# A change to a kernel

A Trainium2 kernel in raw Bass. Each change is traced through the code before it is run; then its result is given, and at the end why.

## The inputs

From the reference program:

~~~python
D_MODEL = 1024
BATCH = 1
SEQ = 1024
DEPTH = 1
DEC_BATCH = 1
DEC_SEQ = 1024
PAST_LEN = 128
GRID_W = 64
D_ATTN = D_MODEL // 2
HEAD_DIM = 64
N_Q_HEADS = D_ATTN // HEAD_DIM
N_KV_HEADS = 2
Q_PER_KV = N_Q_HEADS // N_KV_HEADS
KV_WIDTH = N_KV_HEADS * HEAD_DIM
Q_BLOCK = 128
ROPE_THETA = 10000.0
ROPE_SECTION = HEAD_DIM // 2
QK_EPS = 1e-6
D_LRU = D_MODEL - D_ATTN
N_LRU_HEADS = 8
LRU_HEAD_DIM = D_LRU // N_LRU_HEADS
CONV_WIDTH = 4
CONV_LEFT = CONV_WIDTH // 2
LRU_C = 8.0
D_MIX = D_ATTN + D_LRU
D_IN_PROJ = D_ATTN + 2 * KV_WIDTH + 2 * D_LRU
N_GROUPS = 4
EXPERTS_PER_GROUP = 4
N_EXPERTS = N_GROUPS * EXPERTS_PER_GROUP
TOP_K = 2
D_EXPERT = 256
LN_EPS = 1e-5
DEEPNORM_ALPHA = (2.0 * DEPTH) ** 0.25
DEEPNORM_BETA = (8.0 * DEPTH) ** -0.25
kernel_name = 'hymba_rglru_axial_gqa_hmoe_encoder'
~~~

The reference program's inputs, by name, type and shape:

~~~text
x_prompt: float32 [1, 1024, 1024]
x_sample: float32 [1, 1024, 1024]
ln_in_g: float32 [1024]
ln_in_b: float32 [1024]
w_in: float32 [1, 1024, 1792]
conv_w: float32 [1, 4, 512]
conv_b: float32 [1, 512]
lru_wa: float32 [1, 2, 8, 64, 64]
lru_ba: float32 [1, 2, 8, 64]
lru_wx: float32 [1, 2, 8, 64, 64]
lru_bx: float32 [1, 2, 8, 64]
lru_lambda: float32 [1, 2, 512]
q_norm_g: float32 [1, 64]
k_norm_g: float32 [1, 64]
attn_out_g: float32 [1, 512]
lru_out_g: float32 [1, 512]
w_out: float32 [1, 1024, 1024]
ln1_g: float32 [1, 1024]
ln1_b: float32 [1, 1024]
router_wg: float32 [1, 1024, 4]
router_bg: float32 [1, 4]
router_we: float32 [1, 1024, 4, 4]
router_be: float32 [1, 4, 4]
exp_w1: float32 [1, 16, 1024, 256]
exp_w3: float32 [1, 16, 1024, 256]
exp_w2: float32 [1, 16, 256, 1024]
ln2_g: float32 [1, 1024]
ln2_b: float32 [1, 1024]
~~~

## The kernel

This version passes the check below. Parts that the changes do not touch are left out, as marked.

~~~python
# ... lines 1 to 4 stand in the diff
F32 = mybir.dt.float32
BF16 = mybir.dt.bfloat16
F16 = mybir.dt.float16
F32R = mybir.dt.float32r
I32 = mybir.dt.int32
U32 = mybir.dt.uint32
ALU = mybir.AluOpType
ACT = mybir.ActivationFunctionType
AX = mybir.AxisListType.X
P = 128
D = 1024
# ... lines 16 to 18 left out
T = SEQS * SEQ
NT = T // P
# ... lines 21 to 38 left out
NE = G * E_IN_G
DE = 256
# ... lines 41 to 45 left out
MT = 2 * NT + NE
SLOTS = MT * P
LN_EPS = 1e-5
QK_EPS = 1e-6
LRU_C = 8.0
ALPHA = 2.0 ** 0.25
# ... lines 52 to 54 left out
class Chain:
    def __init__(self, eng, sem, done=0):
        self.eng, self.sem, self.done, self.n = eng, sem, done, 0
    def __call__(self, ins):
        self.n += 1
        ins.then_inc(self.sem, 1)
        self.eng.wait_ge(self.sem, self.done + self.n)
def rsqrt(dve, link, x, y, t, wide=False):
    rsqrt_guess(dve, link, x, y, t)
    rsqrt_steps(dve, link, x, y, t, wide)
# ... lines 65 to 68 left out
def rsqrt_steps(dve, link, x, y, t, wide=False):
    for _ in range(NEWTON):
        if x.shape[-1] == 1 and not wide:
# ... lines 72 to 82 left out
def build(nc, x, ln_in_g, ln_in_b, w_in, conv_w, conv_b, lru_wa, lru_ba, lru_wx, lru_bx, lru_lambda,
# ... lines 84 to 90 left out
    sum_dram = nc.dram_tensor("sum_dram", (T + P, D), F32, kind="Internal").ap()
# ... lines 92 to 94 left out
    with ExitStack() as whole, ExitStack() as to_routing:
        sb = lambda n, s, d=F32: whole.enter_context(nc.sbuf_tensor(n, s, d))
        of_stage, give_back = whole.enter_context(semaphores(nc))
# ... lines 98 to 100 left out
        with ExitStack() as kept:
# ... lines 102 to 153 left out
            late = lambda n, s: to_routing.enter_context(nc.sbuf_tensor("l_" + n, s, F32, side="right"))
            s_last = late("s_tile1", [P, DW])
            h1 = late("h1_tile", [P, D])
            gain, shift = late("ln1_g_b", [P, D]), late("ln1_b_b", [P, D])
            mv, rr = late("mv1", [P, 2]), late("rstds", [P, 2])
            last_shift = late("last_shift", [P, 1])
            h1_stored = sem("h1_stored")
            attend(nc, sem, lambda: (give_back('a_'), give_back('b_')), q_t, q_in, w_out, out_g, wo_hi_early, wo_lo_early, ln1_g, ln1_b, router_bg, router_be, r_w, w_r, ident, k_hi, k_lo, v_all, lru_dram, lru_sums, h_dram, q_dram, h1_dram, sum_dram,
                   logits, s_last, h1, gain, shift, mv, rr, last_shift, h1_stored)
        sb = lambda n, s, d=F32: whole.enter_context(nc.sbuf_tensor(n, s, d))
# ... lines 164 to 169 left out
        with ExitStack() as kept:
# ... lines 171 to 176 left out
            with ExitStack() as room:
# ... lines 178 to 181 left out
                tiles, hot_tile = r("tiles", [P, MT, 2 * NT], F16), r("hot_tile", [P, MT, 2 * NT], F16)
# ... lines 183 to 196 left out
        def sem(name):
            own.append(nc.alloc_semaphore(prefix + name))
            return own[-1]
# ... lines 200 to 208 left out
def project_xy(nc, sem, y_stored, x, ln_g, ln_b, w_in, ident, identr, xc_dram, y_dram, k_hi, k_lo, v_all, wq_raw, wq_hi, raw, wq_lo,
               spare, h_dram, ht_hi_dram, ht_lo_dram, lru_vectors, lru_rows, quarter_decay, nhalf_decay,
               router, r_w, w_r, ln_rows):
    with ExitStack() as ctx:
        sb = lambda n, s, d=F32: ctx.enter_context(nc.sbuf_tensor(n, s, d))
        ps = lambda n, s, d=F32: ctx.enter_context(nc.psum_tensor(n, s, d))
        NF = 2 * FT
        NB = 4
        BW = NF * P // NB
# ... lines 218 to 220 left out
        g_b, b_b = ln_rows
# ... lines 222 to 235 left out
        def small(*shape):
# ... lines 237 to 241 left out
        stats = small(2, 12)
        mv = small(2, 2)
        ln1_cols = small(2, KD)
        var, tmp, rstd, shift = [small(2) for n in range(4)]
# ... lines 246 to 254 left out
        x_in = [sem(f"x_tile_loaded{j}") for j in range(2)]
        dve_link = sem("dve_link_a")
        stats_done = sem("stats_done")
        xn_done = sem("normalised")
# ... lines 259 to 281 left out
        def _(sp):
            w_rows = w_in[0].rearrange("(k p) n -> p k n", p=P)[:, :, QKVW:QKVW + NF * P]
            def load_tile(t):
                sp.dma_start(xt[t % 2], x[t * P:(t + 1) * P, :]).then_inc(x_in[t % 2], 16)
            for t in range(2):
                load_tile(t)
            for b in range(NB):
                if b == 0:
                    sp.dma_start(g_b[:], row(ln_g, D)).then_inc(ln_sem, 16)
                    sp.dma_start(b_b[:], row(ln_b, D)).then_inc(ln_sem, 16)
# ... lines 292 to 323 left out
        def _(pe):
# ... lines 325 to 333 left out
            def project(c, f):
# ... lines 335 to 341 left out
                cols = slice(f * P, (f + 1) * P)
# ... lines 343 to 353 left out
        def _(act):
            def split(b):
                cols = slice(b * BW, (b + 1) * BW)
                act.wait_ge(w_in_sem[b], 16)
                act.activation(w_hi[:, :, cols], raw[:, :, cols], ACT.Copy).then_inc(hi_made, 1)
            def normalise(c):
                act.wait_ge(stats_done, c)
                for j in range(2):
                    act.activation(xt[j], xt[j], ACT.Identity, bias=shift[:, j:j + 1], scale=rstd[:, j:j + 1])\
                       .then_inc(xn_done, 1)
# ... lines 364 to 374 left out
            def store_turned(c):
                u = c % 2
                tiles = lambda dram: dram[2 * c:2 * c + 2].rearrange("j p n -> p j n")
                halves = lambda v: v[:, u, :].bitcast(F32).rearrange("p (j n) -> p j n", j=2)
                act.wait_ge(hi_done, 2 * c + 2)
                act.dma_start(tiles(ht_hi_dram), halves(k_hi)).then_inc(t_stored[u], 16)
                act.wait_ge(lo_done, 2 * c + 2)
                act.dma_start(tiles(ht_lo_dram), halves(k_lo)).then_inc(t_stored[u], 16)
# ... lines 383 to 461 left out
        def _(dve):
# ... lines 463 to 465 left out
            def split(f):
                cols = slice(f * P, (f + 1) * P)
# ... lines 468 to 470 left out
            def norms(c):
                for j in range(2):
                    dve.wait_ge(x_in[j], 16 * c + 16)
# ... lines 474 to 479 left out
                if c >= 2:
                    dve.wait_ge(xn_done, 2 * c - 2)
                link(dve.tensor_scalar(var[:], mv[:, :, 1], LN_EPS, None, ALU.add))
                rsqrt(dve, link, var[:], rstd[:], tmp[:])
                if c:
                    dve.scalar_tensor_tensor(shift[:], mv[:, :, 0], -1.0, rstd[:], ALU.mult, ALU.mult)\
                       .then_inc(stats_done, 1)
            def whole_norm():
                dve.wait_ge(ln_sem, 32)
                for t in range(2):
                    dve.scalar_tensor_tensor(ht[t], xt[t], mv[:, t, 0:1], g_b[:], ALU.subtract, ALU.mult).then_inc(hg_done, 1)
                    dve.wait_ge(hg_done, t + 1)
                    dve.scalar_tensor_tensor(ht[t], ht[t], rstd[:, t:t + 1], b_b[:], ALU.mult, ALU.add).then_inc(h_done, 1)
            def gain(c):
                for j in range(2):
                    t = 2 * c + j
                    dve.wait_ge(xn_done, t - 1)
                    dve.wait_ge(h_stored[j], 16 * c)
                    dve.wait_ge(tr_done, t - 1)
                    dve.tensor_tensor(ht[j], xt[j], g_b[:], ALU.mult).then_inc(hg_done, 1)
# ... lines 500 to 598 left out
def qkv_lru(nc, sem, clear_old, xy_stored, raw, w_hi, w_lo, spare, q_g, k_g, rope, ident, identr, ht_hi_dram, ht_lo_dram, k_hi, k_lo, v_all, q_dram,
            lru_wa, lru_wx, xc_dram, y_dram, lru_dram, gb, quarter_decay, nhalf_decay, lru_sums, w_out, r_w, w_r, h_dram,
            small_rooms, q_ahead, q_in, gains, out_g, wo_hi, wo_lo):
    with ExitStack() as ctx:
        sb = lambda n, s, d=F32: ctx.enter_context(nc.sbuf_tensor(n, s, d))
        ps = lambda n, s, d=F32: ctx.enter_context(nc.psum_tensor(n, s, d))
        SUMS = 800
        UNITS = [(s, f) for s in range(SEQS) for f in range(FT)]
        NU = len(UNITS)
        TILES = [NT - 1, NT - 2] + list(range(NT - 2))
        turned_last = lambda t: [v[:, 1, :].rearrange("p (j k n) -> p j k n", j=2, k=KD)[:, t % 2] for v in (k_hi, k_lo)]
        GROUPS = [[0]] + [[2 * g - 1, 2 * g] for g in range(1, NU)] + [[NT - 1]]
        NG = 4
        GH = 2 * NG
        hr, k_st, g_b, (ss, ms, tmp, rs) = small_rooms
# ... lines 614 to 675 left out
        x_in = [sem(f"lru_x_loaded{j}") for j in range(2)]
# ... lines 677 to 682 left out
        root_done = sem("root_done")
# ... lines 684 to 703 left out
        def _(sp):
# ... lines 705 to 728 left out
            rows = w_out[0].rearrange("(k p) n -> p k n", p=P)
# ... lines 730 to 785 left out
        def _(pe):
            def sums(n, out, first=SUMS):
                pe.wait_ge(ones_made, 1)
                pe.wait_ge(squared, n + 1)
                for c in range(TPS):
                    last = pe.matmul(out[:, first + c:first + c + 1], r[n % 2][:, 1, c * P:(c + 1) * P], ones[:, 0:1],
                                     start=True, stop=True)
                return last
# ... lines 794 to 891 left out
        def _(act):
# ... lines 893 to 911 left out
            def split(t):
# ... lines 913 to 916 left out
                rows = by_head(rt[u])
# ... lines 918 to 927 left out
            def evict_k(t):
# ... lines 929 to 932 left out
                cols = slice(TILES[t] * P, (TILES[t] + 1) * P)
# ... lines 934 to 952 left out
            def gate_tanhs(n, pair):
# ... lines 954 to 962 left out
                for b in (2 * pair, 2 * pair + 1):
                    act.wait_ge(gates_done, GH * n + b + 1)
                    act.activation(dst[:, d, b % 2 * 512:(b % 2 + 1) * 512], gp[b % 2][:], ACT.Tanh,
                                   bias=gb[:, 2 * d + of_input, f:f + 1], scale=0.5).then_inc(sig_done, 1)
            def decays(n):
# ... lines 968 to 976 left out
                for d in range(2):
                    nhalf = nhalf_decay[:, d, f:f + 1]
                    act.activation(a[:, d], a[:, d], ACT.Exp, bias=nhalf, scale=nhalf).then_inc(da_done, 1)
            def root(n):
# ... lines 981 to 1128 left out
        def _(pool):
# ... lines 1130 to 1136 left out
            for kind in range(2):
                gain = g_b[:, kind:kind + 1, :]
# ... lines 1139 to 1159 left out
            def split(t):
                u = t % 2
                rows = by_head(rt[u])
# ... lines 1163 to 1175 left out
def attend(nc, sem, clear_old, q_t, q_in, w_out, out_g, w_hi_early, w_lo_early, ln_g, ln_b, router_bg, router_be, r_w, w_r, ident,
           k_hi, k_lo, v_all, lru_dram, lru_sums, h_dram, q_dram, h1_dram, sum_dram, logits,
           s_last, h1, g_b, b_b, mv, rr, last_shift, h1_stored):
    with ExitStack() as ctx:
        sb = lambda n, s, d=F32: ctx.enter_context(nc.sbuf_tensor("d_" + n, s, d))
        ps = lambda n, s, d=F32: ctx.enter_context(nc.psum_tensor("d_" + n, s, d))
# ... lines 1182 to 1194 left out
        var = sb("vars", [P, 2])
# ... lines 1196 to 1220 left out
        tmp = sb("tmp_a", [P, 2])
        hb = sb("h_tile", [P, DW])
        stats = sb("stats1", [P, 12])
# ... lines 1224 to 1261 left out
        stats_done = sem("ln1_half_stats_done")
        ln_done = sem("ln1_stats_done")
        xn_done = sem("ln1_normalised")
# ... lines 1265 to 1509 left out
        def _(dve):
            dve.memset(ones[:], 1.0).then_inc(ones_made, 1)
            dve.memset(var[:], 1.0).then_inc(ones_made, 1)
# ... lines 1513 to 1560 left out
            def add_parts(t, u, i):
# ... lines 1562 to 1566 left out
                dve.reciprocal(rinv[:, pair], rsum[:, u, pair]).then_inc(rinv_done, 1)
# ... lines 1568 to 1580 left out
            def half_stats(t, half):
                dve.nop(nofuse=True)
                dve.bn_stats(stats[:, 6 * half:6 * half + 6], s_t[t][:, 512 * half:512 * half + 512]).then_inc(stats_done, 1)
            def norm_start(link, t, post, late):
                if late:
                    dve.wait_ge(stats_done, 2 * (t - 1))
# ... lines 1587 to 1592 left out
                if late:
                    dve.wait_ge(xn_done, t - 1)
                some = slice(0 if post else 1, 2)
                rsqrt_guess(dve, link, var[:, some], rr[:, some], tmp[:, some])
            def norm_end(link, t, post, late):
                some = slice(0 if post else 1, 2)
                rsqrt_steps(dve, link, var[:, some], rr[:, some], tmp[:, some], wide=True)
                if late:
                    dve.tensor_scalar(shift1[:], mv[:, 0:1], rr[:, 1:2], -1.0, ALU.mult, ALU.mult).then_inc(ln_done, 1)
# ... lines 1602 to 1620 left out
            def aux(t, u, h, post, late):
# ... lines 1622 to 1646 left out
                if h == 5 and late:
                    dve.wait_ge(ln_done, t - 1)
# ... lines 1649 to 1669 left out
            dve.wait_ge(ln_done, t - 1)
# ... lines 1671 to 1676 left out
            for cut in range(3):
                dve.wait_ge(attn_proj, cut + 1)
                add_attn(0, cut, last_out[3 + cut]).then_inc(sum_made, 1)
                if cut:
# ... lines 1681 to 1683 left out
                    dve.bn_stats(stats[:, 6 * half:6 * half + 6], s[:, halves[half]]).then_inc(last_stats, 1)
            dve.wait_ge(last_stats, 2)
            dve.nop(nofuse=True)
            dve.wait_ge(xn_done, t)
# ... lines 1688 to 1693 left out
        def _(pool):
            def affine(t, u):
                pool.wait_ge(xn_done, t + 2)
                pool.wait_ge(h1_stored, 32 * t + 32)
                for half in range(2):
                    part = slice(half * 512, (half + 1) * 512)
                    pool.tensor_tensor(h1[:, part], s_t[u][:, part], g_b[:, part], ALU.mult).then_inc(hg_done, 1)
# ... lines 1701 to 1717 left out
def route(nc, sem, logits, lists, tile_expert, split_next, before_last, last_tile, h1_dram, sum_dram,
          exp_w1, exp_w3, exp_w2, up_w, down_w, last_rows, h1_stored, ix, xg, gathered, room, banks,
          w_in, up_hi_made, down_hi_made, tables_done, while_listed, sb):
    lanes, hot_lane, tiles, hot_tile, picked = room
# ... lines 1722 to 1742 left out
    both = sb("both", [P, NT, NE], BF16)
# ... lines 1744 to 1800 left out
    spread = sem("numbers_spread")
# ... lines 1802 to 1804 left out
    rows, g_b, b_b, row_shift, rr = last_rows
    rows_normal = sem("last_rows_normalised")
    def on_pool(pool):
        link = Chain(pool, pool_link)
# ... lines 1809 to 1813 left out
        link(pool.affine_select(out=tri_f[:], in_=tri_f[:], compare_op=ALU.is_gt, fill=-1.0, base=0,
                                pattern=[[1, P]], channel_multiplier=-1))
# ... lines 1816 to 1832 left out
        pool.tensor_tensor(rows[:, 0:D], rows[:, 0:D], b_b[:], ALU.add).then_inc(last_h1, 2)
# ... lines 1834 to 1841 left out
        pool.wait_ge(h1_stored, 32 * NT + 32)
# ... lines 1843 to 1849 left out
    def on_sp(sp):
        load_expert(sp, exp_w1, exp_w3, exp_w2, up_w[0], down_w[0], 0, 0, w_in[0])
        sp.wait_ge(last_h1, 2)
        for dst in (h1_dram, sum_dram):
            sp.dma_start(dst[T - P:T, 0:D], last_rows[0][:, 0:D]).then_inc(h1_stored, 16)
        load_expert(sp, exp_w1, exp_w3, exp_w2, up_w[0], down_w[0], 1, 1, w_in[1])
    def on_act(act):
        act.activation(rows[:, 0:D], rows[:, 0:D], ACT.Identity, bias=row_shift[:], scale=rr[:, 1:2]).then_inc(rows_normal, 1)
# ... lines 1858 to 1860 left out
        act.activation(lanes[:], lane_f[:].unsqueeze(2).broadcast_to([P, P, PAIRS]), ACT.Copy).then_inc(spread, 1)
        act.wait_ge(gap_done, 1)
        act.activation(x2[:], gap[:], ACT.Exp).then_inc(x2_done, 1)
        act.activation(tiles[:], tile_f[:].unsqueeze(2).broadcast_to([P, MT, PAIRS]), ACT.Copy).then_inc(spread, 1)
# ... lines 1865 to 1870 left out
    def on_dve(dve):
        link = Chain(dve, dve_link)
# ... lines 1873 to 1903 left out
        dve.reciprocal(m2[:], m1[:]).then_inc(weights_ready, 1)
# ... lines 1905 to 1925 left out
        dve.wait_ge(spread, 2)
        NP = PAIRS // PARTS
        for n in range(PARTS):
            some = slice(n * NP, (n + 1) * NP)
            link(dve.tensor_tensor(hot_tile[:, :, some], part[:, 1, some].unsqueeze(1).broadcast_to([P, MT, NP]),
                                   tiles[:, :, some], ALU.is_equal))
# ... lines 1932 to 1938 left out
        link(dve.scalar_tensor_tensor(past[:], tiles[:, :, 0:NE], float(P), upto[:].unsqueeze(1).broadcast_to([P, MT, NE]),
# ... lines 1940 to 1954 left out
        evens = tiles[:, :, 0].rearrange("p (n u) -> p n u", u=2)[:, :, 0]
# ... lines 1956 to 1980 left out
def experts(nc, sem, logits, exp_w1, exp_w3, exp_w2, up_w, down_w, ident, lists, tile_expert, split_next, before_last, last_tile,
            h1_dram, sum_dram, ix, xg, last_rows, h1_stored, room, sum_rows, rows_in, norm_rows, ln_g, ln_b, out):
    with ExitStack() as ctx:
        sb = lambda n, s, d=F32: ctx.enter_context(nc.sbuf_tensor("e_" + n, s, d))
        ps = lambda n, s, d=F32: ctx.enter_context(nc.psum_tensor("e_" + n, s, d))
        scratch = ctx.enter_context(ExitStack())
        HALF = KD // 2
        UP_PARTS = 4
# ... lines 1989 to 1993 left out
        t_all = ps("t_ps", [P, KD, P])
        t_ps = [t_all[:, c * HALF:(c + 1) * HALF] for c in range(2)]
        y_all = ps("y_ps", [P, D])
        y_ps = [y_all[:, c * 512:(c + 1) * 512] for c in range(2)]
        a_ps = ps("a_ps", [P, 2 * DE])
        h_ps = ps("h_ps", [P, KE, P])
        go = sem("go")
        ix_done = sem("index_ready")
        x_in = [sem(f"rows_gathered{u}") for u in range(2)]
# ... lines 2003 to 2013 left out
        xl_done = [sem(f"xt_lo_done{c}") for c in range(2)]
# ... lines 2015 to 2021 left out
        yt_done = [sem(f"yt_done{c}") for c in range(2)]
        gate_done = sem("gate_ready")
        own_done = sem("own_gate_taken")
        y_added = sem("y_added")
        banks = (y_ps[0][:, 0:NE * NT], y_ps[1][:, 0:NE * NT], a_ps[:], h_ps[:].rearrange("p k n -> p (k n)")[:, 0:MT])
        route_pool, route_sp, route_act, route_dve, route_pe = route(
            nc, sem, logits, lists, tile_expert, split_next, before_last, last_tile, h1_dram, sum_dram, exp_w1, exp_w3, exp_w2,
            up_w, down_w, last_rows, h1_stored, ix, xg, x_in, room, banks, w_in, up_hi_made, down_hi_made, tables_done, lambda dve: first_tile_free(dve),
            lambda n, s, d=F32: scratch.enter_context(nc.sbuf_tensor("r_" + n, s, d)))
        scratch.close()
        own_gate = [sb(f"own_gate{u}", [P, 1]) for u in range(2)]
        xt_hi = [sb(f"xt_hi{u}", [P, KD, P], F32R) for u in range(2)]
        xt_lo = [sb(f"xt_lo{u}", [P, KD, P], F32R) for u in range(2)]
        sg = sb("sg", [P, DE])
        hid = sb("hid", [P, DE])
        ht_hi = sb("ht_hi", [P, KE, P], F32R)
        ht_lo = sb("ht_lo", [P, KE, P], F32R)
        sx = [sb(f"sx{u}", [P, 1], U32) for u in range(2)]
        gate = [sb(f"gate{u}", [P, 1]) for u in range(2)]
        yt = [sb(f"yt{u}", [P, D]) for u in range(2)]
        silu_ready = sb("silu_ready", [P, 1])
        norm_pool, norm_sp_rows, norm_sp, norm_act, norm_dve, norm_pe = last_norm(
            nc, sem, ln_g, ln_b, sum_dram, out, sum_rows, rows_in, norm_rows,
            (t_all[:].rearrange("p k n -> p (k n)"), y_all[:]), (h1_stored, xl_done, yt_done), sb, ps)
        block = ctx.enter_context(nc.Block())
        def buffer(w, e, rows):
            return w[:, bass.ds(e % 2, 1), rows, :].rearrange("p o k n -> p (o k) n")
        def expert_of(eng, j):
            return eng.value_load(tile_expert[0:1, bass.ds(j, 1)], min_val=0, max_val=NE - 1)
        def to_split(eng, j):
            return eng.value_load(split_next[0:1, bass.ds(j, 1)], min_val=0, max_val=NE - 1)
        up_lo_parts = ((up_lo_made, UP_PARTS - 1), (up_lo_pool, 1))
        down_lo_parts = ((down_lo_made, DOWN_PARTS - 1), (down_lo_pool, 1))
        lo_parts = up_lo_parts + down_lo_parts
        def make_up_lo(eng, e, i, made):
            rows = slice(i * (KD // UP_PARTS), (i + 1) * (KD // UP_PARTS))
            eng.wait_ge(up_hi_made, UP_PARTS * e + i + 1)
            eng.nop(nofuse=True)
            eng.tensor_tensor(buffer(up_lo, e, rows), buffer(up_raw, e, rows), buffer(up_hi, e, rows).bitcast(F32),
                              ALU.subtract).then_inc(made, 1)
        def make_down_lo(eng, e, k, made):
            row_k = slice(k, k + 1)
            eng.wait_ge(down_hi_made, DOWN_PARTS * e + k + 1)
            eng.nop(nofuse=True)
            eng.tensor_tensor(buffer(down_lo, e, row_k), buffer(down_raw, e, row_k),
                              buffer(down_hi, e, row_k).bitcast(F32), ALU.subtract).then_inc(made, 1)
        def run_tiles(eng, begin, ahead, split_first, up, turn, down, turn_hid, split_rest, last_down=None, turned_first=None,
                      keep=None):
            def tile(j, u, is_first=False):
                begin(j, u)
                e = to_split(eng, j) if split_first or split_rest else None
                if split_first:
                    with eng.If(e > 0):
# ... lines 2075 to 2083 left out
                if split_rest:
                    with eng.If(e > 0):
                        split_rest(e)
            eng.wait_ge(tables_done, 1)
            last = eng.value_load(last_tile[0:1, 0:1], min_val=NE - 1, max_val=MT - 1)
            last_expert = expert_of(eng, last) if last_down else None
# ... lines 2090 to 2095 left out
            def pair(n, then=None):
                with eng.If(last > 2 * n):
# ... lines 2098 to 2102 left out
            with eng.Fori(1, MT // 4) as n:
                pair(2 * n, lambda: pair(2 * n + 1))
            if keep:
                keep(last, 1, eng.value_load(before_last[0:1, 0:1], min_val=NE - 2, max_val=MT - 2))
# ... lines 2107 to 2113 left out
        def first_tile_free(dve):
# ... lines 2115 to 2117 left out
            for c in range(2):
                dve.sem_inc(xl_done[c], 1)
# ... lines 2120 to 2142 left out
        def _(pool):
            def ahead(j, u):
                pool.wait_ge(ix_done, j + 1)
                pool.nop(nofuse=True)
                pool.indirect_dma_start(xg[u][:], None, h1_dram, bass.IndirectOffsetOnAxis(ix[u][:, 0:1], 0))\
                    .then_inc(x_in[u], 16)
# ... lines 2149 to 2151 left out
            def down(j, u):
                pool.wait_ge(gate_done, j + 1)
                pool.nop(nofuse=True)
                pool.wait_ge(yt_done[0], j + 2)
                pool.nop(nofuse=True)
                pool.wait_ge(yt_done[1], j + 2)
# ... lines 2158 to 2160 left out
                pool.indirect_dma_start(sum_dram, bass.IndirectOffsetOnAxis(sx[u][:, 0:1], 0), yt[u][:], None,
# ... lines 2162 to 2167 left out
            pool.wait_ge(x_in[1], 8 * last + 24)
            pool.nop(nofuse=True)
            pool.wait_ge(x_in[0], 8 * last + 40)
            pool.nop(nofuse=True)
        @block.tensor
        def _(pe):
            def turn(j, u):
                pe.wait_ge(x_in[u], 8 * (j - u) + 16)
                for c in range(2):
                    pe.wait_ge(xl_done[c], j + 1)
# ... lines 2178 to 2181 left out
            def up(j, u):
# ... lines 2183 to 2185 left out
                for k in range(KD):
# ... lines 2187 to 2191 left out
                    if k % HALF == 0:
                        pe.wait_ge(xl_done[k // HALF], j + 2)
                    w = [buffer(part, e, slice(k, k + 1)).rearrange("p o n -> p (o n)") for part in (up_hi, up_lo)]
                    last = three_pass(pe, a_ps[:], (xt_hi[u][:, k, :], xt_lo[u][:, k, :]), w, k == 0, k == KD - 1)
# ... lines 2196 to 2207 left out
            def down_with(j, u, e):
# ... lines 2209 to 2211 left out
                for c in range(2):
                    pe.wait_ge(yt_done[c], j + 1)
                    for k in range(KE):
                        w = [buffer(part, e, slice(k, k + 1)).rearrange("p o n -> p (o n)")[:, c * 512:(c + 1) * 512]
# ... lines 2216 to 2222 left out
        def _(act):
            act.sem_inc(go, 1)
            for c in range(2):
                act.sem_inc(yt_done[c], 1)
            def split_up(e, parts):
                for i in parts:
                    rows = slice(i * (KD // UP_PARTS), (i + 1) * (KD // UP_PARTS))
                    act.wait_ge(go, 1)
                    act.activation(buffer(up_hi, e, rows), buffer(up_raw, e, rows), ACT.Copy).then_inc(up_hi_made, 1)
# ... lines 2232 to 2234 left out
            def split_rest(e):
                for k in range(DOWN_PARTS):
                    act.wait_ge(go, 1)
                    act.activation(buffer(down_hi, e, slice(k, k + 1)), buffer(down_raw, e, slice(k, k + 1)), ACT.Copy)\
# ... lines 2239 to 2242 left out
            def up(j, u):
                act.wait_ge(a_done, j + 2)
                act.wait_ge(hid_done, j + 1)
                act.activation(sg[:], a_ps[:, 0:DE], ACT.Silu).then_inc(sg_done, 1)
# ... lines 2247 to 2250 left out
            def down(j, u):
                act.wait_ge(gate_done, j + 1)
                for c in range(2):
                    act.wait_ge(y_done[c], j + 1)
                    act.activation(yt[u][:, c * 512:(c + 1) * 512], y_ps[c], ACT.Copy, scale=gate[u][:, 0:1])\
                       .then_inc(yt_done[c], 1)
# ... lines 2257 to 2264 left out
        def _(dve):
            def index(j, u):
                dve.nop(nofuse=True)
                dve.tensor_copy(ix[u][:], lists[:, bass.ds(j, 1)]).then_inc(ix_done, 1)
            def ahead(j, u):
                dve.wait_ge(t_done[1], j - 1)
                dve.wait_ge(own_done, j - 1)
                index(j, u)
# ... lines 2273 to 2280 left out
            def up(j, u):
                dve.wait_ge(sg_done, j + 1)
                dve.tensor_tensor(hid[:], sg[:], a_ps[:, DE:2 * DE], ALU.mult).then_inc(hid_done, 1)
            def turn(j, u):
                for c in range(2):
                    part = slice(c * HALF, (c + 1) * HALF)
                    dve.wait_ge(xh_done[c], j + 1)
                    dve.tensor_tensor(xt_lo[u][:, part], t_ps[c], xt_hi[u][:, part].bitcast(F32), ALU.subtract)\
                       .then_inc(xl_done[c], 1)
# ... lines 2290 to 2292 left out
                dve.tensor_copy(own_gate[u][:], xg[u][:, bass.ds(e + D, 1)]).then_inc(own_done, 1)
# ... lines 2294 to 2296 left out
            def keep(j, u, landed=None):
                need(dve, y_added, 16 * (j - 1 if landed is None else landed))
                dve.nop(nofuse=True)
                dve.tensor_copy(gate[u][:], own_gate[u][:])
                dve.nop(nofuse=True)
                dve.tensor_copy(sx[u][:], lists[:, bass.ds(j, 1)]).then_inc(gate_done, 1)
            def rest_of_first():
                make_up_lo(dve, 0, UP_POOL, up_lo_pool)
                make_down_lo(dve, 0, 0, down_lo_made)
                make_down_lo(dve, 0, 1, down_lo_pool)
            route_dve(dve)
            split_first(0)
# ... lines 2309 to 2347 stand in the diff
    xn_done = sem("rows_normalised")
    xg_done = sem("row_gain_done")
    o_done = sem("rows_done")
    own_gain = sem("dve_row_gain_done")
    own_done = sem("dve_rows_done")
    total_done = sem("total_done")
# ... lines 2354 to 2381 stand in the diff
        pe.wait_ge(consts, 2)
        pe.wait_ge(rows_in, 32)
        for n, (row, taken, behind) in enumerate(((g_row, xl_done, 3), (b_row, yt_done, 2))):
            for half, cols in enumerate(HALVES):
# ... lines 2386 to 2476 stand in the diff
            if n:
                act.wait_ge(sums_done, n)
            act.activation(junk, x[t], ACT.Copy, accum_out=total[g][:, i:i + 1]).then_inc(total_done, 1)
            act.wait_ge(total_done, n + 1)
            act.activation(less_mean[g][:, i:i + 1], total[g][:, i:i + 1], ACT.Copy, scale=-1.0 / D).then_inc(mean_done, 1)
            act.wait_ge(mean_done, n + 1)
            act.activation(junk, x[t], ACT.Square, bias=less_mean[g][:, i:i + 1],
# ... lines 2484 to 2490 stand in the diff
        act.activation(warm[:], eps[:], ACT.Sqrt)
        for n, kept in enumerate((g_b, b_b)):
            for half, cols in enumerate(HALVES):
# ... lines 2494 to 2530 stand in the diff
          "router_we", "router_be", "exp_w1", "exp_w3", "exp_w2", "ln2_g", "ln2_b"]
def rope_table():
    import numpy as np
    grid_w, theta, half = 64, 10000.0, HD // 4
    inv_freq = (theta ** (-np.arange(half, dtype=np.float32) / half)).astype(np.float32)
    pos = np.arange(SEQ)
    tab = np.zeros((P, TPS, 2, 2, 2, half), np.float32)
    for sec, where in enumerate((pos // grid_w, pos % grid_w)):
        ang = where.astype(np.float32)[:, None] * inv_freq
        cos = np.cos(ang).reshape(TPS, P, half).transpose(1, 0, 2)
# ... lines 2541 to 2545 left out
def kernel(**inputs):
    import numpy as np
    import concourse.bacc as bacc
    from concourse.bass_utils import run_bass_kernel_spmd
# ... lines 2550 to 2559 left out
~~~

## The check

Each version is built for the chip and then run in the instruction-level simulator with its race detector on. The run must end, and the outputs must be finite and agree with the reference within bounds. A version can fail by a data race, a semaphore race, a deadlock, NaN or inf, wrong values, a read of memory that it has not written, or a refusal by the build. The simulator fills memory that was never written with NaN and refuses most reads of bytes that still belong to an earlier tile.

## Change 1, to the kernel above

~~~diff
--- before.py
+++ after.py
@@ -1,4 +1,5 @@
 import math
+from collections import Counter
 from contextlib import ExitStack, contextmanager
 import concourse.bass as bass
 from concourse import mybir
@@ -2309,39 +2310,41 @@
             run_tiles(dve, skip, ahead, split_first, up, turn, skip, turn_hid, split_rest, turned_first=rest_of_first, keep=keep)
             norm_dve(dve)
 def last_norm(nc, sem, ln_g, ln_b, sum_dram, out, x, x_in, rows, wide, ended, sb, ps):
-    SIZES = (2, 2, 4, 4, 2, 2)
+    SIZES = (2, 2, 4, 4, 4)
     GT = max(SIZES)
     FIRSTS = [sum(SIZES[:g]) for g in range(len(SIZES))]
     NG = len(SIZES)
-    POOL_GAIN = (0, 1, 2, 4)
-    DVE_ALL = (3, 6, 9, 11, 14, 15)
-    ACT_SUMS = (3, 5)
-    SUMMED = [t for g in ACT_SUMS for t in range(FIRSTS[g], FIRSTS[g] + SIZES[g])]
-    ON_ACT = (0, 1, 2, 4, 5, 7, 12, 13, 8, 10)
-    SHARED = [t for t in ON_ACT if t not in POOL_GAIN]
-    STORES = (0, 3, 1, 2, 6, 4, 5, 7, 12, 9, 13, 11, 8, 14, 10, 15)
+    ACT_SUMS = (1, 4)
+    LOADS = (1, 0, 9, 3, 8, 11, 10, 2, 4, 12, 14, 5, 7, 15, 6, 13)
+    STORES = (0, 3, 1, 2, 10, 8, 9, 6, 7, 4, 11, 14, 5, 13, 12, 15)
+    ORDER = (0, 1, 3, 2, 4)
+    MEASURED = (1, 0, 9, 8, 11, 10, 4, 7, 5, 6)
+    SUMMED = (3, 2, 12, 14, 13, 15)
+    NORMALISED = (0, 1, 10, 9, 11, 5, 4, 13, 12, 15)
+    POOL_GAIN = (0, 1, 10, 9, 11, 5)
+    POOL_DONE = (0, 1, 10, 9, 11, 5, 12)
+    DVE_GAIN = (4, 13, 12, 15)
+    OWN_GAIN = (3, 2, 8, 14, 6, 7)
+    DVE_DONE = (3, 2, 8, 6, 7, 4, 14, 13, 15)
     g_row, b_row, g_b, b_b, junk = rows
     h1_stored, xl_done, yt_done = ended
     ones = sb("c_ones", [1, P])
     eps = sb("c_eps", [P, 1])
     warm = sb("c_warm", [P, 1])
-    stats = [sb(f"c_stats{j}", [P, GT, 12]) for j in range(2)]
-    root = [sb(f"c_root{g}", [P, GT]) for g in range(NG)]
-    small = [ps(f"c_small{j}", [P, 8, GT]) for j in range(2)]
-    mv = [s[:, 0:2, :].rearrange("p m n -> p (m n)").rearrange("p (n m) -> p n m", m=2) for s in small]
-    nhalf, tmp = [[s[:, m, :] for s in small] for m in (2, 3)]
-    guess = sb("c_guess", [P, GT])
-    rstd = [sb(f"c_rstd{g}", [P, GT]) for g in range(NG)]
-    shift = [sb(f"c_shift{g}", [P, GT]) for g in range(NG)]
-    less_mean = [sb(f"c_less_mean{g}", [P, GT]) for g in range(NG)]
-    total = [sb(f"c_total{g}", [P, GT]) for g in range(NG)]
-    spread_sum = [sb(f"c_spread_sum{g}", [P, GT]) for g in range(NG)]
+    stats = [None if g in ACT_SUMS else sb(f"c_stats{g}", [P, GT, 12]) for g in range(NG)]
+    small = ps("c_small", [P, NG, 4, GT])
+    mv = [small[:, g, 0:2, :].rearrange("p m n -> p (m n)").rearrange("p (n m) -> p n m", m=2) for g in range(NG)]
+    nhalf, tmp = [[small[:, g, m, :] for g in range(NG)] for m in (2, 3)]
+    root, guess, rstd, shift, less_mean, total, spread_sum = [
+        [sb(f"c_{n}{g}", [P, GT]) for g in range(NG)]
+        for n in ("root", "guess", "rstd", "shift", "less_mean", "total", "spread_sum")]
     rows_in = sem("norm_rows_loaded")
     consts = sem("norm_constants_made")
     spread = sem("norm_rows_spread")
     kept_done = sem("norm_rows_in_sbuf")
     pool_gain = sem("pool_gain_done")
     link_done = sem("norm_dve_link")
+    stats_done = sem("row_stats_done")
     mv_done = sem("mean_var_done")
     root_done = sem("norm_root_done")
     ln_done = sem("norm_stats_done")
@@ -2354,28 +2357,32 @@
     mean_done = sem("less_mean_done")
     sums_done = sem("row_sums_done")
     stored = sem("stored")
-    NORMS = (0, 1, 2, 4, 3, 5)
-    FROM_STATS = [g for g in NORMS if g not in ACT_SUMS]
     HALVES = [slice(512 * half, 512 * half + 512) for half in range(2)]
     def place(t):
         g = max(g for g in range(NG) if FIRSTS[g] <= t)
         return g, t - FIRSTS[g]
+    def measured(eng, g):
+        tiles = range(FIRSTS[g], FIRSTS[g] + SIZES[g])
+        if g in ACT_SUMS:
+            eng.wait_ge(sums_done, max(SUMMED.index(t) for t in tiles) + 1)
+        else:
+            eng.wait_ge(mv_done, max(MEASURED.index(t) for t in tiles) + 1)
     def on_sp_rows(sp):
         sp.wait_ge(h1_stored, 32 * NT + 32)
         for dst, src in ((g_row, ln_g), (b_row, ln_b)):
             sp.dma_start(dst, src.rearrange("(o n) -> o n", o=1)).then_inc(rows_in, 16)
     def on_sp(sp):
-        for t in range(NT):
+        for t in LOADS:
             sp.dma_start(x[t], sum_dram[t * P:(t + 1) * P, :]).then_inc(x_in[t], 16)
         for t in STORES[:-1]:
-            if t in DVE_ALL:
-                sp.wait_ge(own_done, DVE_ALL.index(t) + 1)
+            if t in DVE_DONE:
+                sp.wait_ge(own_done, DVE_DONE.index(t) + 1)
             else:
-                sp.wait_ge(o_done, ON_ACT.index(t) + 1)
+                sp.wait_ge(o_done, POOL_DONE.index(t) + 1)
             sp.dma_start(out[t * P:(t + 1) * P, :], x[t]).then_inc(stored, 16)
         t = STORES[-1]
         for half, cols in enumerate(HALVES):
-            sp.wait_ge(own_done, len(DVE_ALL) + half)
+            sp.wait_ge(own_done, len(DVE_DONE) + half)
             sp.dma_start(out[t * P:(t + 1) * P, cols], x[t][:, cols]).then_inc(stored, 16)
         sp.wait_ge(stored, 16 * NT + 16)
     def on_pe(pe, last):
@@ -2386,91 +2393,160 @@
                 pe.wait_ge(taken[half], last + behind)
                 pe.matmul(wide[n][:, cols], ones[:], row[:, cols], start=True, stop=True).then_inc(spread, 1)
     def on_dve(dve):
-        link = Chain(dve, link_done)
-        def moments(t):
+        links = Counter()
+        guess_at, half_at, tmp_at, rstd_at = {}, {}, {}, {}
+        def linked(ins):
+            links["done"] += 1
+            ins.then_inc(link_done, 1)
+            return links["done"]
+        def stats_of(t):
             g, i = place(t)
-            j = NORMS.index(g) % 2
             dve.wait_ge(x_in[t], 16)
             for half, cols in enumerate(HALVES):
-                last = dve.bn_stats(stats[j][:, i, 6 * half:6 * half + 6], x[t][:, cols])
-            if i == SIZES[g] - 1:
-                link(last)
-                for i in range(SIZES[g]):
-                    last = dve.bn_aggr(mv[j][:, i], stats[j][:, i])
-                last.then_inc(mv_done, 1)
-        def norm(g):
-            j, n = NORMS.index(g) % 2, SIZES[g]
-            mean, var = mv[j][:, 0:n, 0], mv[j][:, 0:n, 1]
-            dve.wait_ge(root_done, NORMS.index(g) + 1)
-            link(dve.reciprocal(guess[:, 0:n], root[g][:, 0:n]))
+                last = dve.bn_stats(stats[g][:, i, 6 * half:6 * half + 6], x[t][:, cols])
+            last.then_inc(stats_done, 1)
+        def mean_var(t):
+            g, i = place(t)
+            dve.wait_ge(stats_done, MEASURED.index(t) + 1)
+            dve.bn_aggr(mv[g][:, i], stats[g][:, i]).then_inc(mv_done, 1)
+        def halve(g):
+            n = SIZES[g]
+            measured(dve, g)
             if g in ACT_SUMS:
-                link(dve.tensor_scalar(nhalf[j][:, 0:n], spread_sum[g][:, 0:n], -0.5 / D, -0.5 * LN_EPS / ALPHA ** 2,
-                                       ALU.mult, ALU.add))
+                ins = dve.tensor_scalar(nhalf[g][:, 0:n], spread_sum[g][:, 0:n], -0.5 / D, -0.5 * LN_EPS / ALPHA ** 2,
+                                        ALU.mult, ALU.add)
             else:
-                link(dve.tensor_scalar(nhalf[j][:, 0:n], var, LN_EPS / ALPHA ** 2, -0.5, ALU.add, ALU.mult))
-            link(dve.tensor_tensor(tmp[j][:, 0:n], nhalf[j][:, 0:n], guess[:, 0:n], ALU.mult))
-            link(dve.tensor_tensor(tmp[j][:, 0:n], tmp[j][:, 0:n], guess[:, 0:n], ALU.mult))
-            link(dve.scalar_tensor_tensor(rstd[g][:, 0:n], tmp[j][:, 0:n], 1.5, guess[:, 0:n], ALU.add, ALU.mult))
+                ins = dve.tensor_scalar(nhalf[g][:, 0:n], mv[g][:, 0:n, 1], LN_EPS / ALPHA ** 2, -0.5, ALU.add, ALU.mult)
+            half_at[g] = linked(ins)
+        def invert(g):
+            n = SIZES[g]
+            dve.wait_ge(root_done, ORDER.index(g) + 1)
+            guess_at[g] = linked(dve.reciprocal(guess[g][:, 0:n], root[g][:, 0:n]))
+        def step_one(g):
+            n = SIZES[g]
+            dve.wait_ge(link_done, max(half_at[g], guess_at[g]))
+            tmp_at[g] = linked(dve.tensor_tensor(tmp[g][:, 0:n], nhalf[g][:, 0:n], guess[g][:, 0:n], ALU.mult))
+        def step_two(g):
+            n = SIZES[g]
+            dve.wait_ge(link_done, tmp_at[g])
+            tmp_at[g] = linked(dve.tensor_tensor(tmp[g][:, 0:n], tmp[g][:, 0:n], guess[g][:, 0:n], ALU.mult))
+        def step_three(g):
+            n = SIZES[g]
+            dve.wait_ge(link_done, tmp_at[g])
+            rstd_at[g] = linked(dve.scalar_tensor_tensor(rstd[g][:, 0:n], tmp[g][:, 0:n], 1.5, guess[g][:, 0:n],
+                                                         ALU.add, ALU.mult))
+        def shifts(g):
+            n = SIZES[g]
+            dve.wait_ge(link_done, rstd_at[g])
             if g in ACT_SUMS:
                 for i in range(n):
                     last = dve.tensor_scalar(shift[g][:, i:i + 1], rstd[g][:, i:i + 1], less_mean[g][:, i:i + 1], None,
                                              ALU.mult)
-                last.then_inc(ln_done, 1)
-                return
-            dve.tensor_scalar(less_mean[g][:, 0:n], mean, -1.0, None, ALU.mult)
-            dve.scalar_tensor_tensor(shift[g][:, 0:n], mean, -1.0, rstd[g][:, 0:n], ALU.mult, ALU.mult)\
-               .then_inc(ln_done, 1)
+            else:
+                mean = mv[g][:, 0:n, 0]
+                dve.tensor_scalar(less_mean[g][:, 0:n], mean, -1.0, None, ALU.mult)
+                last = dve.scalar_tensor_tensor(shift[g][:, 0:n], mean, -1.0, rstd[g][:, 0:n], ALU.mult, ALU.mult)
+            last.then_inc(ln_done, 1)
+        def own_gain_of(t):
+            g, i = place(t)
+            if g in ACT_SUMS:
+                dve.wait_ge(sums_done, SUMMED.index(t) + 1)
+            else:
+                dve.wait_ge(ln_done, ORDER.index(g) + 1)
+            dve.scalar_tensor_tensor(x[t], x[t], less_mean[g][:, i:i + 1], wide[0], ALU.add, ALU.mult).then_inc(own_gain, 1)
+        def own_rest_of(t):
+            g, i = place(t)
+            dve.wait_ge(ln_done, ORDER.index(g) + 1)
+            dve.wait_ge(own_gain, OWN_GAIN.index(t) + 1)
+            dve.scalar_tensor_tensor(x[t], x[t], rstd[g][:, i:i + 1], wide[1], ALU.mult, ALU.add).then_inc(own_done, 1)
         def gain(t):
-            dve.wait_ge(spread, 2)
-            dve.wait_ge(xn_done, ON_ACT.index(t) + 1)
+            dve.wait_ge(xn_done, NORMALISED.index(t) + 1)
             dve.tensor_tensor(x[t], x[t], wide[0], ALU.mult).then_inc(xg_done, 1)
-        def whole(t, pieces=(slice(0, D),)):
-            g, i = place(t)
-            dve.wait_ge(spread, 4)
-            dve.wait_ge(ln_done, NORMS.index(g) + 1)
-            dve.scalar_tensor_tensor(x[t], x[t], less_mean[g][:, i:i + 1], wide[0], ALU.add, ALU.mult).then_inc(own_gain, 1)
-            dve.wait_ge(own_gain, DVE_ALL.index(t) + 1)
+        def offset(t, pieces=(slice(0, D),)):
+            dve.wait_ge(xg_done, DVE_GAIN.index(t) + 1)
             for cols in pieces:
-                dve.scalar_tensor_tensor(x[t][:, cols], x[t][:, cols], rstd[g][:, i:i + 1], wide[1][:, cols],
-                                         ALU.mult, ALU.add).then_inc(own_done, 1)
+                dve.tensor_tensor(x[t][:, cols], x[t][:, cols], wide[1][:, cols], ALU.add).then_inc(own_done, 1)
         dve.memset(ones[:], 1.0).then_inc(consts, 1)
         dve.memset(eps[:], LN_EPS / ALPHA ** 2).then_inc(consts, 1)
-        moments(0)
-        moments(1)
-        moments(2)
-        norm(0)
-        moments(3)
-        moments(4)
-        norm(1)
-        moments(5)
-        moments(6)
-        moments(7)
-        whole(3)
-        moments(12)
-        norm(2)
-        moments(13)
-        whole(6)
-        norm(4)
-        for t in (5, 7, 12, 13):
-            gain(t)
-        norm(3)
-        whole(9)
-        gain(8)
-        gain(10)
-        whole(11)
-        norm(5)
-        whole(14)
-        whole(15, HALVES)
+        stats_of(1)
+        stats_of(0)
+        mean_var(1)
+        mean_var(0)
+        stats_of(9)
+        halve(0)
+        invert(0)
+        mean_var(9)
+        step_one(0)
+        step_two(0)
+        step_three(0)
+        shifts(0)
+        stats_of(8)
+        mean_var(8)
+        stats_of(11)
+        dve.wait_ge(spread, 4)
+        own_gain_of(3)
+        stats_of(10)
+        mean_var(11)
+        mean_var(10)
+        stats_of(4)
+        halve(3)
+        mean_var(4)
+        halve(1)
+        own_gain_of(2)
+        invert(1)
+        invert(3)
+        step_one(1)
+        step_one(3)
+        step_two(1)
+        step_two(3)
+        step_three(1)
+        step_three(3)
+        shifts(1)
+        shifts(3)
+        own_rest_of(3)
+        stats_of(7)
+        own_gain_of(8)
+        mean_var(7)
+        stats_of(5)
+        stats_of(6)
+        mean_var(5)
+        mean_var(6)
+        own_rest_of(2)
+        halve(2)
+        invert(2)
+        own_gain_of(14)
+        step_one(2)
+        own_rest_of(8)
+        step_two(2)
+        step_three(2)
+        shifts(2)
+        own_gain_of(6)
+        own_gain_of(7)
+        halve(4)
+        invert(4)
+        own_rest_of(6)
+        step_one(4)
+        own_rest_of(7)
+        step_two(4)
+        gain(4)
+        step_three(4)
+        offset(4)
+        shifts(4)
+        own_rest_of(14)
+        gain(13)
+        gain(12)
+        offset(13)
+        gain(15)
+        offset(15, HALVES)
     def on_act(act):
         def take_root(g):
-            j, n = NORMS.index(g) % 2, SIZES[g]
+            n = SIZES[g]
+            measured(act, g)
             if g in ACT_SUMS:
-                act.wait_ge(sums_done, SUMMED.index(FIRSTS[g]) + n)
                 act.activation(root[g][:, 0:n], spread_sum[g][:, 0:n], ACT.Sqrt, bias=eps[:], scale=1.0 / D)\
                    .then_inc(root_done, 1)
-                return
-            act.wait_ge(mv_done, FROM_STATS.index(g) + 1)
-            act.activation(root[g][:, 0:n], mv[j][:, 0:n, 1], ACT.Sqrt, bias=eps[:]).then_inc(root_done, 1)
+            else:
+                act.activation(root[g][:, 0:n], mv[g][:, 0:n, 1], ACT.Sqrt, bias=eps[:]).then_inc(root_done, 1)
         def sums(t):
             (g, i), n = place(t), SUMMED.index(t)
             act.wait_ge(x_in[t], 16)
@@ -2484,7 +2560,7 @@
                            accum_out=spread_sum[g][:, i:i + 1]).then_inc(sums_done, 1)
         def normalise(t):
             g, i = place(t)
-            act.wait_ge(ln_done, NORMS.index(g) + 1)
+            act.wait_ge(ln_done, ORDER.index(g) + 1)
             act.activation(x[t], x[t], ACT.Identity, bias=shift[g][:, i:i + 1], scale=rstd[g][:, i:i + 1])\
                .then_inc(xn_done, 1)
         act.wait_ge(consts, 2)
@@ -2494,37 +2570,50 @@
                 act.wait_ge(spread, 2 * n + half + 1)
                 act.activation(kept[:, cols], wide[n][:, cols], ACT.Copy).then_inc(kept_done, 1)
         take_root(0)
+        sums(3)
         normalise(0)
         normalise(1)
+        sums(2)
         take_root(1)
-        normalise(2)
-        sums(8)
-        sums(9)
+        take_root(3)
+        sums(12)
+        normalise(10)
+        normalise(9)
+        normalise(11)
+        sums(14)
         take_root(2)
-        sums(10)
+        sums(13)
+        sums(15)
+        take_root(4)
+        normalise(5)
         normalise(4)
-        normalise(5)
-        take_root(4)
-        normalise(7)
-        sums(11)
+        normalise(13)
         normalise(12)
-        normalise(13)
-        take_root(3)
-        sums(14)
-        normalise(8)
-        normalise(10)
-        sums(15)
-        take_root(5)
+        normalise(15)
     def on_pool(pool):
-        pool.wait_ge(kept_done, 4)
-        for n, t in enumerate(ON_ACT):
+        def gain(t):
+            pool.wait_ge(xn_done, NORMALISED.index(t) + 1)
+            pool.tensor_tensor(x[t], x[t], g_b, ALU.mult).then_inc(pool_gain, 1)
+        def offset(t):
             if t in POOL_GAIN:
-                pool.wait_ge(xn_done, n + 1)
-                pool.tensor_tensor(x[t], x[t], g_b, ALU.mult).then_inc(pool_gain, 1)
                 pool.wait_ge(pool_gain, POOL_GAIN.index(t) + 1)
             else:
-                pool.wait_ge(xg_done, SHARED.index(t) + 1)
+                pool.wait_ge(xg_done, DVE_GAIN.index(t) + 1)
             pool.tensor_tensor(x[t], x[t], b_b, ALU.add).then_inc(o_done, 1)
+        pool.wait_ge(kept_done, 4)
+        gain(0)
+        gain(1)
+        offset(0)
+        offset(1)
+        gain(10)
+        gain(9)
+        offset(10)
+        gain(11)
+        offset(9)
+        gain(5)
+        offset(11)
+        offset(5)
+        offset(12)
     return on_pool, on_sp_rows, on_sp, on_act, on_dve, on_pe
 _NAMES = ["ln_in_g", "ln_in_b", "w_in", "conv_w", "conv_b", "lru_wa", "lru_ba", "lru_wx", "lru_bx", "lru_lambda",
           "q_norm_g", "k_norm_g", "attn_out_g", "lru_out_g", "w_out", "ln1_g", "ln1_b", "router_wg", "router_bg",
~~~

### Trace

1. The hunks, in order.
- Import of `Counter`.
- Constants: `SIZES` becomes (2,2,4,4,4), so `FIRSTS` = [0,2,4,8,12]; `ACT_SUMS` = (1,4); new order tuples. `stats`, `guess` and the small vectors become one per group. The two PSUM tensors `c_small0/1` become one tensor `c_small` of shape [P,5,4,4], holding `mv`, `nhalf`, `tmp` of every group. New semaphore `stats_done`.
- `measured` added; `on_sp` loads in `LOADS` order and waits on `own_done` and `o_done` through `DVE_DONE` and `POOL_DONE`.
- `on_dve` split into small steps with `link_done` counted by `linked`; new order.
- `take_root` waits through `measured`; `normalise` indexes `ORDER`.
- New ScalarE order; GpSimd split into `gain` and `offset`.

2. Groups. g0 = tiles 0,1; g1 = 2,3; g2 = 4..7; g3 = 8..11; g4 = 12..15. `MEASURED` holds the ten tiles of g0, g2, g3 and `SUMMED` the six of g1, g4, so all sixteen are covered.

3. Do the tuples match issue order?
- `stats_of`: 1,0,9,8,11,10,4,7,5,6, and `mean_var` in the same order: equal to `MEASURED`.
- `sums`: 3,2,12,14,13,15 = `SUMMED`.
- `take_root` and `shifts`: 0,1,3,2,4 = `ORDER`.
- `normalise`: 0,1,10,9,11,5,4,13,12,15 = `NORMALISED`.
- `own_gain_of`: 3,2,8,14,6,7 = `OWN_GAIN`. VectorE `gain`: 4,13,12,15 = `DVE_GAIN`.
- `own_done` increments: 3,2,8,6,7, `offset(4)`, 14, `offset(13)`, then two for `offset(15, HALVES)`: `DVE_DONE`, total 10. The last stores wait for 9 and 10.
- GpSimd gains 0,1,10,9,11,5 and offsets 0,1,10,9,11,5,12 match `POOL_GAIN`, `POOL_DONE`.
- `stored`: 15 whole stores and 2 halves give 17 × 16 = 272 = `16 * NT + 16` with NT = 16. Every count agrees.

4. Is there a wait cycle?
- g0: `invert(0)` needs `root_done` 1; `take_root(0)` needs `mv_done` 2, given by `mean_var(0)` earlier on VectorE.
- `own_gain_of(3)` needs `sums_done` 1; `sums(3)` follows `take_root(0)` directly.
- `halve(1)` needs `sums_done` 2; `sums(2)` sits behind `normalise(1)`, which needs `ln_done` 1 from `shifts(0)`, already issued.
- `invert(3)` needs `root_done` 3; `take_root(3)` needs `mv_done` 6, from `mean_var(10)`.
- `invert(2)` needs `root_done` 4; `take_root(2)` needs `mv_done` 10 (`mean_var(6)`) and sits behind `normalise(10)`, which needs `ln_done` 3 from `shifts(3)`. Both come before `invert(2)`.
- `invert(4)` needs `root_done` 5; `take_root(4)` needs only `sums_done` 6.
- `gain(4)` needs `xn_done` 7, needing `ln_done` 4, issued at `shifts(2)`. `gain(13)` needs `ln_done` 5, from `shifts(4)` just before. No cycle forms.

5. Tile data in SBUF. `own_gain_of(3)` writes `x[3]` after `sums_done` ≥ 1, which the last ScalarE read of that tile increments; tile 2 uses 2 and tile 14 uses 4. `less_mean[1]` and `less_mean[4]` are written before that increment, behind `mean_done`. `own_gain_of(8)` waits `ln_done` 3, which chains back through `mv_done` to the `bn_stats` of tile 8. VectorE's `wide` reads all follow `dve.wait_ge(spread, 4)`, which replaces the waits removed from `gain` and `whole`. `rstd` reads wait on `ln_done`. These accesses are ordered.

6. The VectorE chain. Each step waits on `link_done` for its producer: `step_one` on `max(half_at[g], guess_at[g])`, `step_two` and `step_three` on `tmp_at[g]`, `shifts` on `rstd_at[g]`. For g0 the values are half 1, guess 2, tmp 3, tmp 4, rstd 5. Same-engine reads after writes are covered. Each of these instructions takes at most one tensor input from PSUM: `nhalf` or `tmp` or a column of `mv`, with `guess` and `rstd` in SBUF. The writes to PSUM are fp32.

7. Size of `c_small`. 5 × 4 × 4 × 4 B = 320 B per partition on all 128 partitions, far below a 2 KiB bank. Group g starts at byte 64·g, so all groups lie together. The allocator's placement is not printed; with a bank-aligned start the tensor sits in one bank, and groups 0 to 4 are neighbours within 320 B in any case. The Trainium skill, PSUM — Partial Sum Buffer, states that two different engines on one bank and quadrant at once collide, whether at the same bytes or at disjoint columns and even read against read, and that guards must go by bank. Who touches it? VectorE in `mean_var`, `halve`, `step_*`, `shifts`; ScalarE in `act.activation(root[g][:, 0:n], mv[g][:, 0:n, 1], ACT.Sqrt, ...)` for g = 0, 3, 2.

8. `take_root(0)`. It waits `mv_done` ≥ 2 and reads `mv[0]` at bytes 0..31. On VectorE, after `mean_var(0)` come `stats_of(9)` (SBUF only) and `halve(0)`. `halve(0)` waits in `measured` for `mv_done` ≥ 2, the same count, then runs `dve.tensor_scalar(nhalf[g][:, 0:n], mv[g][:, 0:n, 1], ...)`: it reads `mv[0]` and writes `nhalf[0]` at bytes 32..39 of the same bank. Does anything order it against the ScalarE read? The wait `dve.wait_ge(root_done, ORDER.index(g) + 1)` is in `invert(0)`, which is issued after `halve(0)`. In the other direction ScalarE waits only on `consts`, `spread` and `mv_done`; it never waits on `link_done`. In the removed `norm`, the `root_done` wait stood before the `nhalf` write; splitting out `halve` put the write ahead of it. The ScalarE read and the VectorE write of one bank are unordered.

9. Later groups. `take_root(3)` waits `mv_done` ≥ 6. VectorE then runs `halve(3)`, `mean_var(4)` (writes `mv[2]`, bytes 128..) and `halve(1)` (writes `nhalf[1]`), all before `invert(3)` waits for `root_done` 3: three more unordered accesses. `take_root(2)` against `halve(2)` repeats the pattern at `mv_done` 10. Since `halve(g)` reads and writes within 48 B of what `take_root(g)` reads, the placement of the tensor would have to cut between `mv[g]` and `nhalf[g]` for all three groups to avoid the write pair, which one boundary cannot do.

10. Remaining places. `junk` writes are serialised by `act.wait_ge(sums_done, n)` and `mean_done`. GpSimd touches only `x`, `g_b`, `b_b` in SBUF behind `kept_done` 4, and each offset waits on its gain. Stores follow the last writer's count from step 3. SBUF grows by one `stats` tensor and a few 16 B vectors; PSUM use shrinks. The ScalarE copies out of `wide` end before `take_root(0)`, whose `root_done` VectorE awaits ahead of its first `wide` read.

11. Weighing. Counts, wait order, operands and SBUF accesses hold. The fault found is the missing order between the ScalarE read of `mv[0]` in `take_root(0)` and the VectorE access of the same PSUM bank in `halve(0)`; it is absent on every schedule, though an actual overlap in time depends on timing. It is met first, with groups 3 and 2 repeating it. The version is expected to fail by a PSUM bank conflict reported as a data race.

Verdict before the run: it fails with a data race (chance of passing: 22 in 100).

### Result

The version failed with a data race.

~~~text
PsumBankConflict: PSUM bank conflict (core 0): Activation READ(e_c_small) and the earlier DVE WRITE(e_c_small) both use PSUM bank 6, partitions 0-31, and nothing orders them: the earlier instruction is DVE instruction #2106 and engine Activation is only synchronized with DVE instructions through #2103.
Prior Instruction I-16459 : DVE TensorScalarPtr wait:S[d_mean_var_done]>=2 out=[dt.float32@e_c_small_set+8:[[80, 128], [1, 2]]] in=[dt.float32@e_c_small_set+1:[[80, 128], [2, 2]], 0.000007071067811865476, -0.5] op0=AluOpType.add reverse0=False op1=AluOpType.mult reverse1=False apply_transpose=False is_tensor_scalar_addr=False is_scalar_tensor_tensor=False is_tensor_tensor_scan=False negate_second_output=False  update:S[d_norm_dve_link]++1
Current Instruction I-15087 : ACT Activation wait:S[d_mean_var_done]>=2 out=[dt.float32@e_c_root0_set:[[4, 128], [1, 2]]] in=[dt.float32@e_c_small_set+1:[[80, 128], [2, 2]], dt.float32@e_c_eps_set:[[1, 128], [1, 1]], 1, 0] func=ActivationFunctionType.Sqrt  update:S[d_norm_root_done]++1
~~~

## Trying a fix

Step 8 found this: DVE #2106 is `halve(0)` writing `nhalf[0]` at element 8 of `e_c_small`, and I-15087 is `take_root(0)` reading element 1 in bank 6. Moving `mv` into SBUF takes ScalarE off the bank for groups 0, 3 and 2, keeping the early `halve`.

~~~diff
--- before.py
+++ after.py
@@ -2333,10 +2333,10 @@
     warm = sb("c_warm", [P, 1])
     stats = [None if g in ACT_SUMS else sb(f"c_stats{g}", [P, GT, 12]) for g in range(NG)]
-    small = ps("c_small", [P, NG, 4, GT])
-    mv = [small[:, g, 0:2, :].rearrange("p m n -> p (m n)").rearrange("p (n m) -> p n m", m=2) for g in range(NG)]
-    nhalf, tmp = [[small[:, g, m, :] for g in range(NG)] for m in (2, 3)]
+    small = ps("c_small", [P, NG, 2, GT])
+    nhalf, tmp = [[small[:, g, m, :] for g in range(NG)] for m in (0, 1)]
     root, guess, rstd, shift, less_mean, total, spread_sum = [
         [sb(f"c_{n}{g}", [P, GT]) for g in range(NG)]
         for n in ("root", "guess", "rstd", "shift", "less_mean", "total", "spread_sum")]
+    mv = [None if g in ACT_SUMS else sb(f"c_mv{g}", [P, GT, 2]) for g in range(NG)]
     rows_in = sem("norm_rows_loaded")
     consts = sem("norm_constants_made")
~~~

Only VectorE then touches `c_small`, and `mv` is in SBUF, where both engines read it behind the same `mv_done` counts and no one writes it again. No wait or count changes. The new cost is three 32 B tensors, 96 B per partition before any padding, allocated last so that the other tensors keep their addresses. The SBUF total is not printed, and a second fault could have been hidden by the first; both risks look small. Chance of passing: 83 in 100.

The patched version passed the check.

The run confirms that the missing order on `c_small` was the fault and that no further one fails the check; the patched version was not run on a chip.

The patch cures it: `mv` is in SBUF, so only VectorE accesses `c_small`, and `halve(g)` may still overlap `take_root(g)`. It gives up `mv`'s place in PSUM, costing 96 B of SBUF per partition before padding. Groups 3 and 2 were not tested alone.

## Why change 1 failed

The deciding rule is from the Trainium skill, PSUM — Partial Sum Buffer: two engines must not access one bank and quadrant unordered, even at disjoint columns. Before the change, `dve.wait_ge(root_done, NORMS.index(g) + 1)` in `norm` put each group's ScalarE read ahead of its `nhalf` write.

On a chip an overlap raises `PSUM_COLLISION` and can give the reader wrong data; both instructions are released by the same count (not run).

The trace in hindsight. Step 8 decided it.

Step 1, "become one per group": `stats` is made only for groups 0, 2 and 3 (`None` for those in `ACT_SUMS`), and of the small SBUF vectors only `guess` was not already one per group.

Step 5, "`rstd` reads wait on `ln_done`": this holds for `normalise` and `own_rest_of`; `shifts` reads `rstd` behind `link_done`, as step 6 has it.

Step 8, "reads `mv[0]` at bytes 0..31": `take_root(0)` reads `mv[0][:, 0:2, 1]`, bytes 4..7 and 12..15.

Step 10, "a few 16 B vectors" of growth: these vectors fall from 37 (6 × 6 + 1) to 35 (7 × 5).

Step 10, "PSUM use shrinks", rested on a guess at placement: in bytes it grows from 256 to 320 per partition, and shrinks only if each tensor takes a bank.

Step 7 left placement open; the message puts both accesses of group 0 in bank 6. Step 3 took NT = 16 from left-out lines; it equals the sum of `SIZES`.

To carry over. When a serial chain is split into reorderable steps, or small PSUM tensors are merged into one, list every access to each bank and quadrant by engine and find the wait, or the chain of waits, that orders each cross-engine pair. Two engines that wait on the same producer count are not ordered against each other by that count.
